# Activation transposes moved from the TensorEngine to DMA transposes on the SP queue, with a two-slot staging buffer and rotating DMA semaphores

A Trainium2 kernel in raw Bass for eight cores, reviewed for correctness before it was run.

## The reference

~~~python
import jax, jax.numpy as jnp
from jax import lax
import numpy as np
D_MODEL = 1024
BATCH = 8
SEQ = 2048
DEPTH = 1
DEC_BATCH = 128
DEC_SEQ = 8
PAST_LEN = 16384
PAGE_SIZE = 128
MIX_WIDTH = D_MODEL
CONV_DIM = MIX_WIDTH // 2
CONV_GROUPS = 8
CONV_K = 3
HEADS_B = 8
HEAD_DIM_B = (MIX_WIDTH - CONV_DIM) // HEADS_B
CHUNK_DIM = HEADS_B * HEAD_DIM_B
CHUNK = 128
D_FF = ((8 * D_MODEL // 3 + 127) // 128) * 128
PLE_DIM = 256
IN_COLS = 3 * CONV_DIM + 2 * CHUNK_DIM
EPS = 1e-6
kernel_name = "hymba_conv_gmlp_macaron_step"
def rmsnorm(x, g):
    xf = x.astype(jnp.float32)
    y = xf * lax.rsqrt(jnp.mean(xf * xf, axis=-1, keepdims=True) + EPS)
    return (y * g.astype(jnp.float32)).astype(x.dtype)
def swiglu(x, w_gate, w_up, w_down):
    return (jax.nn.silu(x @ w_gate) * (x @ w_up)) @ w_down
def causal_dwconv(prev, z, w):
    L = z.shape[1]
    full = jnp.concatenate([prev, z], axis=1)
    y = sum(w[k] * full[:, k:k + L] for k in range(CONV_K))
    return y, full[:, full.shape[1] - (CONV_K - 1):]
def chunk_spatial_mix(v, w_s, b_s):
    B, L, H, D = v.shape
    n_chunks = -(-L // CHUNK)
    pad = n_chunks * CHUNK - L
    vp = jnp.pad(v, ((0, 0), (0, pad), (0, 0), (0, 0))).reshape(B, n_chunks, CHUNK, H, D)
    causal = jnp.tril(jnp.ones((CHUNK, CHUNK), dtype=bool))
    wm = jnp.where(causal[None], w_s, jnp.zeros_like(w_s))
    out = jnp.einsum('hts,bcshd->bcthd', wm, vp) + b_s.T[None, None, :, :, None]
    return out.reshape(B, n_chunks * CHUNK, H, D)[:, :L]
def layer(x, p_emb, conv_prev,
          ffn1_pre_g, ffn1_post_g, ffn1_w_gate, ffn1_w_up, ffn1_w_down,
          mix_pre_g, mix_post_g, w_in, conv_w, v_norm_g, w_s, b_s, out_g_a, out_g_b, w_out,
          ffn2_pre_g, ffn2_post_g, ffn2_w_gate, ffn2_w_up, ffn2_w_down,
          ple_w_gate, ple_w_proj, ple_post_g):
    B, L, _ = x.shape
    h = x + 0.5 * rmsnorm(swiglu(rmsnorm(x, ffn1_pre_g), ffn1_w_gate, ffn1_w_up, ffn1_w_down), ffn1_post_g)
    n = rmsnorm(h, mix_pre_g)
    proj = n @ w_in
    o = 0
    b_a = proj[..., o:o + CONV_DIM]; o += CONV_DIM
    c_a = proj[..., o:o + CONV_DIM]; o += CONV_DIM
    h_a = proj[..., o:o + CONV_DIM]; o += CONV_DIM
    u = proj[..., o:o + CHUNK_DIM]; o += CHUNK_DIM
    v = proj[..., o:o + CHUNK_DIM]
    conv_out, new_conv = causal_dwconv(conv_prev, c_a * h_a, conv_w)
    y_a = b_a * conv_out
    v_n = rmsnorm(v.reshape(B, L, HEADS_B, HEAD_DIM_B), v_norm_g)
    mixed = chunk_spatial_mix(v_n, w_s, b_s)
    y_b = (u.reshape(B, L, HEADS_B, HEAD_DIM_B) * mixed).reshape(B, L, CHUNK_DIM)
    n_cur = ((L - 1) % CHUNK) + 1
    v_cur = v_n[:, L - n_cur:]
    y = jnp.concatenate([rmsnorm(y_a, out_g_a), rmsnorm(y_b, out_g_b)], axis=-1) @ w_out
    h = h + rmsnorm(y, mix_post_g)
    h = h + 0.5 * rmsnorm(swiglu(rmsnorm(h, ffn2_pre_g), ffn2_w_gate, ffn2_w_up, ffn2_w_down), ffn2_post_g)
    gate = jax.nn.sigmoid(h @ ple_w_gate)
    h = h + rmsnorm(gate * (p_emb @ ple_w_proj), ple_post_g)
    return h, new_conv, v_cur
def setup_inputs(seed: int = 0) -> dict:
    key = jax.random.key(seed)
    ks = iter(jax.random.split(key, 40))
    f32 = jnp.float32
    def nrm(shape, scale):
        return jax.random.normal(next(ks), shape, f32) * scale
    def gain(shape):
        return 1.0 + 0.05 * jax.random.normal(next(ks), shape, f32)
    d = {}
    d["x_prompt"] = nrm((BATCH, SEQ, D_MODEL), 1.0)
    d["x_sample"] = nrm((DEC_BATCH, DEC_SEQ, D_MODEL), 1.0)
    d["p_prompt"] = nrm((DEPTH, BATCH, SEQ, PLE_DIM), 1.0)
    d["p_sample"] = nrm((DEPTH, DEC_BATCH, DEC_SEQ, PLE_DIM), 1.0)
    d["state_conv"] = nrm((DEPTH, DEC_BATCH, CONV_K - 1, CONV_DIM), 1.0)
    d["ffn1_pre_g"] = gain((DEPTH, D_MODEL))
    d["ffn1_post_g"] = gain((DEPTH, D_MODEL))
    d["ffn1_w_gate"] = nrm((DEPTH, D_MODEL, D_FF), D_MODEL ** -0.5)
    d["ffn1_w_up"] = nrm((DEPTH, D_MODEL, D_FF), D_MODEL ** -0.5)
    d["ffn1_w_down"] = nrm((DEPTH, D_FF, D_MODEL), D_FF ** -0.5)
    d["mix_pre_g"] = gain((DEPTH, D_MODEL))
    d["mix_post_g"] = gain((DEPTH, D_MODEL))
    d["w_in"] = nrm((DEPTH, D_MODEL, IN_COLS), D_MODEL ** -0.5)
    d["conv_w"] = nrm((DEPTH, CONV_K, CONV_DIM), CONV_K ** -0.5)
    d["v_norm_g"] = gain((DEPTH, HEADS_B, HEAD_DIM_B))
    d["w_s"] = nrm((DEPTH, HEADS_B, CHUNK, CHUNK), CHUNK ** -0.5)
    d["b_s"] = 1.0 + nrm((DEPTH, HEADS_B, CHUNK), 0.1)
    d["out_g_a"] = gain((DEPTH, CONV_DIM))
    d["out_g_b"] = gain((DEPTH, CHUNK_DIM))
    d["w_out"] = nrm((DEPTH, MIX_WIDTH, D_MODEL), MIX_WIDTH ** -0.5)
    d["ffn2_pre_g"] = gain((DEPTH, D_MODEL))
    d["ffn2_post_g"] = gain((DEPTH, D_MODEL))
    d["ffn2_w_gate"] = nrm((DEPTH, D_MODEL, D_FF), D_MODEL ** -0.5)
    d["ffn2_w_up"] = nrm((DEPTH, D_MODEL, D_FF), D_MODEL ** -0.5)
    d["ffn2_w_down"] = nrm((DEPTH, D_FF, D_MODEL), D_FF ** -0.5)
    d["ple_w_gate"] = nrm((DEPTH, D_MODEL, D_MODEL), D_MODEL ** -0.5)
    d["ple_w_proj"] = nrm((DEPTH, PLE_DIM, D_MODEL), PLE_DIM ** -0.5)
    d["ple_post_g"] = gain((DEPTH, D_MODEL))
    return d
def reference(x_prompt, x_sample, p_prompt, p_sample, state_conv,
              ffn1_pre_g, ffn1_post_g, ffn1_w_gate, ffn1_w_up, ffn1_w_down,
              mix_pre_g, mix_post_g, w_in, conv_w, v_norm_g, w_s, b_s, out_g_a, out_g_b, w_out,
              ffn2_pre_g, ffn2_post_g, ffn2_w_gate, ffn2_w_up, ffn2_w_down,
              ple_w_gate, ple_w_proj, ple_post_g):
    hp, hs = x_prompt, x_sample
    conv_p_list, conv_s_list, vp_list, vs_list = [], [], [], []
    for i in range(DEPTH):
        w = (ffn1_pre_g[i], ffn1_post_g[i], ffn1_w_gate[i], ffn1_w_up[i], ffn1_w_down[i],
             mix_pre_g[i], mix_post_g[i], w_in[i], conv_w[i], v_norm_g[i], w_s[i], b_s[i],
             out_g_a[i], out_g_b[i], w_out[i],
             ffn2_pre_g[i], ffn2_post_g[i], ffn2_w_gate[i], ffn2_w_up[i], ffn2_w_down[i],
             ple_w_gate[i], ple_w_proj[i], ple_post_g[i])
        zeros_prev = jnp.zeros((hp.shape[0], CONV_K - 1, CONV_DIM), hp.dtype)
        hp, conv_p, v_p = layer(hp, p_prompt[i], zeros_prev, *w)
        hs, conv_s, v_s = layer(hs, p_sample[i], state_conv[i].astype(hs.dtype), *w)
        conv_p_list.append(conv_p)
        conv_s_list.append(conv_s)
        vp_list.append(v_p)
        vs_list.append(v_s)
    new_conv_prompt = jnp.stack(conv_p_list)
    new_conv_sample = jnp.stack(conv_s_list)
    chunk_v_prompt = jnp.stack(vp_list)
    chunk_v_sample = jnp.stack(vs_list)
    return (hp, hs, new_conv_prompt, new_conv_sample, chunk_v_prompt, chunk_v_sample)
~~~

## The kernel before

This version passed the check below.

~~~python
import numpy as np
import concourse.bass as bass
import concourse.mybir as mybir
from concourse.bass_utils import run_bass_kernel_spmd
F32 = mybir.dt.float32
BF16 = mybir.dt.bfloat16
AF = mybir.ActivationFunctionType
ALU = mybir.AluOpType
AX = mybir.AxisListType
NCORES = 8
D = 1024
FF = 2816
NFF = 22
SEQ = 2048
NSAMP = 128
NTOK = SEQ + NSAMP
WMAX = 1152
PLE = 256
EPS = 1e-6
NSLOT = 8
SLOT_EL = 4096
NFILL = 44
BIGF = 13824
G1PRE, G1POST, GMPRE, GMPOST, G2PRE, G2POST, GPLE = range(7)
NGAIN = 7
CW, CGV, CGA, CGB = 0, 12, 16, 20
NGC = 24
_COLLECT = None
_USED = None
class Ev:
    __slots__ = ("sem", "val", "key", "idx")
    def __init__(self, sem, val, key, idx=None):
        self.sem, self.val, self.key, self.idx = sem, val, key, idx
def _flat(evs, out):
    for e in evs:
        if e is None:
            continue
        if isinstance(e, (list, tuple)):
            _flat(e, out)
        else:
            out.append(e)
    return out
class Eng:
    def __init__(self, nc, e, name):
        self.e, self.name = e, name
        self.sem = nc.alloc_semaphore("sem_" + name)
        self.n = 0
        self.idx = 0
        self.seen = {}
    def wait(self, *evs):
        best = {}
        for ev in _flat(evs, []):
            if ev.key not in best or best[ev.key].val < ev.val:
                best[ev.key] = ev
        for ev in best.values():
            if self.seen.get(ev.key, 0) >= ev.val:
                continue
            self.e.wait_ge(ev.sem, ev.val)
            self.seen[ev.key] = ev.val
            if _COLLECT is not None and ev.idx is not None:
                _COLLECT.add((ev.key, ev.idx))
    def mark(self, ins):
        self.idx += 1
        if _USED is not None and (self.name, self.idx) not in _USED:
            return Ev(self.sem, self.n, self.name, self.idx)
        self.n += 1
        ins.then_inc(self.sem, 1)
        return Ev(self.sem, self.n, self.name, self.idx)
class DmaSem:
    def __init__(self, nc, name):
        self.sem = nc.alloc_semaphore(name)
        self.name = name
        self.n = 0
    def add(self, ins):
        self.n += 16
        ins.then_inc(self.sem, 16)
        return Ev(self.sem, self.n, self.name)
class Bank:
    def __init__(self, ap):
        self.t = ap
        self.free = []
class Pass:
    def __init__(self, idx, rows, tiles, sample):
        self.idx, self.rows, self.tiles, self.sample = idx, rows, tiles, sample
        self.nb = len(rows)
    def blocks(self, ti):
        c0, w = self.tiles[ti]
        return list(range(c0 // 128, (c0 + w) // 128))
PASSES = [
    Pass(0, [128 * b for b in range(8)] + [SEQ], [(0, 384), (384, 384), (768, 384)], 8),
    Pass(1, [1024 + 128 * b for b in range(8)], [(0, 512), (512, 512)], None),
]
def build_program():
    nc = bass.Bass("TRN2", target_bir_lowering=False)
    def din(name, shape):
        return nc.dram_tensor(name, list(shape), F32, kind="ExternalInput").ap()
    def dout(name, shape):
        return nc.dram_tensor(name, list(shape), F32, kind="ExternalOutput").ap()
    x_d = din("x", [NTOK, D])
    pT_d = din("pT", [128, 2, NTOK])
    sc_d = din("sc", [128, 4, 32])
    gain_d = din("gain", [NGAIN, D])
    gcol_d = din("gcol", [128, NGC])
    gv_d = din("gv", [1, 512])
    w_d = din("w", [NFILL, 128, SLOT_EL])
    wsT_d = din("wsT", [128, 8, 128])
    wsS_d = din("wsS", [128, 8, 8])
    bs_d = din("bs", [2, 4, 128])
    y_d = dout("y", [NTOK, D])
    ncp_d = dout("ncp", [128, 8])
    ncs_d = dout("ncs", [128, 128])
    cvp_d = dout("cvp", [128, 512])
    cvs_d = dout("cvs", [128, 512])
    SP = Eng(nc, nc.sync, "sp")
    PE = Eng(nc, nc.tensor, "pe")
    ACT = Eng(nc, nc.scalar, "act")
    DVE = Eng(nc, nc.vector, "dve")
    POOL = Eng(nc, nc.gpsimd, "pool")
    h_t = nc.alloc_sbuf_tensor("h", [128, 9, D], F32)
    nT_t = nc.alloc_sbuf_tensor("nT", [128, 8, WMAX], BF16)
    big_t = nc.alloc_sbuf_tensor("big", [128, 2 * BIGF], BF16)
    ring_t = nc.alloc_sbuf_tensor("ring", [128, NSLOT, SLOT_EL], BF16)
    gain_t = nc.alloc_sbuf_tensor("gains", [128, 3, D], F32)
    zsc_t = nc.alloc_sbuf_tensor("zsc", [128, 2, D], F32)
    sg_t = nc.alloc_sbuf_tensor("sg", [128, 2, 512], F32)
    ident_t = nc.alloc_sbuf_tensor("ident", [128, 128], BF16)
    ones_t = nc.alloc_sbuf_tensor("ones", [128, 128], BF16)
    wmT_t = nc.alloc_sbuf_tensor("wmT", [128, 8, 128], BF16)
    wmTs_t = nc.alloc_sbuf_tensor("wmTs", [128, 8, 128], BF16)
    bbc_t = nc.alloc_sbuf_tensor("bbc", [128, 4, 128], F32)
    gc_t = nc.alloc_sbuf_tensor("gc", [128, NGC], F32)
    st_t = nc.alloc_sbuf_tensor("st", [128, 16, 4], F32)
    sv_t = nc.alloc_sbuf_tensor("sv", [128, 4, 3, 8], F32)
    carry_t = nc.alloc_sbuf_tensor("carry", [128, 4, 2], F32)
    sct_t = nc.alloc_sbuf_tensor("sct", [128, 4, 32], F32)
    ncv_t = nc.alloc_sbuf_tensor("ncv", [128, 4, 32], F32)
    bigf = big_t[:].bitcast(F32)
    hmid = big_t[:, 0:NFF * WMAX].rearrange("p (j s) -> p j s", j=NFF)
    ZR, YAB, MIXO = 0, 4608, 9216
    pT_v = bigf[:, 12672:12672 + 1152].bitcast(BF16).rearrange("p (k s) -> p k s", k=2)
    def nb(b, j0):
        return hmid[:, j0:j0 + 8, b * 128:(b + 1) * 128]
    def nbx(i):
        o = 8192 + 512 * (i % 8)
        return bigf[:, o:o + 512].bitcast(BF16).rearrange("p (k s) -> p k s", k=8)
    def gb(b):
        return zsc_t[:, 0, :] if b == 8 else bigf[:, 1024 * b:1024 * (b + 1)]
    ps = [nc.alloc_psum_tensor("ps%d" % i, [128, 1024], F32) for i in range(4)]
    banks = [Bank(ps[i // 2][:, 512 * (i % 2):512 * (i % 2) + 512]) for i in range(8)]
    rot = {"all": 0, "pair": 0, "tp": 0}
    def get_bank():
        b = banks[rot["all"] % 8]
        rot["all"] += 1
        assert b.free is not None
        PE.wait(b.free)
        b.free = None
        return b
    def get_tp():
        b = banks[6 + rot["tp"] % 2]
        rot["tp"] += 1
        assert b.free is not None
        PE.wait(b.free)
        b.free = None
        return b
    def get_pair():
        i = rot["pair"] % 3
        rot["pair"] += 1
        lo, hi = banks[2 * i], banks[2 * i + 1]
        assert lo.free is not None and hi.free is not None
        PE.wait(lo.free, hi.free)
        lo.free = hi.free = None
        return ps[i], lo, hi
    def mm_group(out_ap, pairs, wait=None):
        PE.wait(wait)
        n = len(pairs)
        ins = None
        for i, (l, r) in enumerate(pairs):
            ins = nc.tensor.matmul(out_ap, l, r, start=(i == 0), stop=(i == n - 1))
        return PE.mark(ins)
    def act(wait, **kw):
        ACT.wait(wait)
        return ACT.mark(nc.scalar.activation(**kw))
    def stt(wait, out, in0, scalar, in1, op0=ALU.mult, op1=ALU.mult):
        DVE.wait(wait)
        return DVE.mark(nc.vector.scalar_tensor_tensor(out=out, in0=in0, scalar=scalar, in1=in1, op0=op0, op1=op1))
    def tt(wait, out, in0, in1, op):
        DVE.wait(wait)
        return DVE.mark(nc.vector.tensor_tensor(out=out, in0=in0, in1=in1, op=op))
    def copy_v(wait, out, in_):
        DVE.wait(wait)
        return DVE.mark(nc.vector.tensor_copy(out, in_))
    slot_sem = [DmaSem(nc, "slot%d" % i) for i in range(NSLOT)]
    slot_rel = [None] * NSLOT
    fill_ev = {}
    wr = {"issued": 0, "used": 0}
    MAXFLY = 3
    FULL, HALF = SLOT_EL, SLOT_EL // 2
    FILL_W = [FULL] * 16 + [HALF] + [FULL] * 5 + [FULL] * 2 + [FULL] * 16 + [HALF] + [FULL] * 2 + [HALF]
    assert len(FILL_W) == NFILL
    def issue_next():
        f = wr["issued"]
        if f >= 2 * NFILL:
            return
        s = f % NSLOT
        POOL.wait(slot_rel[s], fill_ev.get(f - MAXFLY))
        ev = None
        for o in range(0, FILL_W[f % NFILL], HALF):
            ev = slot_sem[s].add(nc.gpsimd.dma_start(out=ring_t[:, s, o:o + HALF], in_=w_d[f % NFILL, :, o:o + HALF]))
        fill_ev[f] = ev
        wr["issued"] += 1
    def release(f, ev):
        slot_rel[f % NSLOT] = ev
        issue_next()
    def next_fill():
        f = wr["used"]
        wr["used"] += 1
        return f, fill_ev[f]
    def slot(f, kw, n):
        return ring_t[:, f % NSLOT, 0:kw * n].rearrange("p (k n) -> p k n", k=kw)
    gain_sem = [DmaSem(nc, "gain%d" % i) for i in range(3)]
    gain_ev = {}
    def gain_load(i, wait=None):
        if i >= 2 * NGAIN:
            return
        SP.wait(wait)
        gain_ev[i] = gain_sem[i % 3].add(nc.sync.dma_start(
            out=gain_t[:, i % 3, :], in_=gain_d[i % NGAIN:i % NGAIN + 1, :].broadcast_to([128, D])))
    def gain(i):
        return gain_t[:, i % 3, :]
    st_n = {"i": 0}
    def rstd_of(src, junk, wait, n, c=1.0):
        e = st_n["i"] % 16
        st_n["i"] += 1
        s = st_t[:, e, :]
        e1 = act(wait, out=junk, in_=src, func=AF.Square, accum_out=s[:, 0:1])
        e2 = act([e1], out=s[:, 1:2], in_=s[:, 0:1], func=AF.Ln, bias=c * EPS, scale=c / n)
        e3 = act([e2], out=s[:, 2:3], in_=s[:, 1:2], func=AF.Exp, scale=-0.5)
        return s[:, 2:3], e3
    tq = []
    nT_ev = {}
    def queue_T(b, src, wait):
        tq.append((b, src, wait))
    def emit_T(bank_of, on_act=True):
        b, src, wait = tq.pop(0)
        bank = bank_of()
        o = bank.t.bitcast(BF16).rearrange("p (k s) -> p k s", k=8)
        PE.wait(wait, ev_ident)
        ins = None
        for k in range(8):
            ins = nc.tensor.transpose(o[:, k, :], src[:, k, :], ident_t[:])
        ev = PE.mark(ins)
        dst = nT_t[:, :, b * 128:(b + 1) * 128]
        if on_act:
            e = act([ev], out=dst, in_=o, func=AF.Copy)
        else:
            e = copy_v([ev], dst, o)
        bank.free = e
        nT_ev[b] = e
        return ev
    h_ev = {}
    def pre(b, gi, dst, junk_wait=None):
        r, e3 = rstd_of(h_t[:, b, :], dst, [h_ev[b], junk_wait], D)
        e = stt([e3, gain_ev[gi]], dst, h_t[:, b, :].rearrange("p (k s) -> p k s", k=8), r,
                gain(gi).rearrange("p (k s) -> p k s", k=8))
        return e
    pc = {"ev": None}
    def pchain(ins):
        pc["ev"] = POOL.mark(ins)
        POOL.wait(pc["ev"])
        return pc["ev"]
    identf = bigf[:, 5952:6080]
    mask_v = bigf[:, 5696:5824]
    mbd_v = bigf[:, 5824:5952]
    pchain(nc.gpsimd.memset(identf, 0.0))
    ev_if = pchain(nc.gpsimd.affine_select(out=identf, in_=identf, compare_op=ALU.not_equal, fill=1.0, base=0,
                                           pattern=[[-1, 128]], channel_multiplier=1))
    for _ in range(3):
        issue_next()
    h_sem = [DmaSem(nc, "h%d" % b) for b in range(9)]
    def x_load(P, b, wait=None):
        SP.wait(wait)
        h_ev[b] = h_sem[b].add(nc.sync.dma_start(out=h_t[:, b, :], in_=x_d[P.rows[b]:P.rows[b] + 128, :]))
    x_load(PASSES[0], 0)
    gain_load(0)
    for b in range(1, 9):
        x_load(PASSES[0], b)
    c_sem = DmaSem(nc, "consts")
    wst_v = bigf[:, 4608:5632].rearrange("p (h s) -> p h s", h=8)
    wss_v = bigf[:, 5632:5696].rearrange("p (h s) -> p h s", h=8)
    c_sem.add(nc.sync.dma_start(out=gc_t[:], in_=gcol_d))
    c_sem.add(nc.sync.dma_start(out=wst_v, in_=wsT_d))
    c_sem.add(nc.sync.dma_start(out=wss_v, in_=wsS_d))
    c_sem.add(nc.sync.dma_start(out=sct_t[:], in_=sc_d))
    for hf in range(2):
        ev_c = c_sem.add(nc.sync.dma_start(out=bbc_t[64 * hf:64 * hf + 64, :, :],
                                           in_=bs_d[hf:hf + 1, :, :].broadcast_to([64, 4, 128])))
    gain_load(1)
    gain_load(2)
    ev_ident = copy_v([ev_if], ident_t[:], identf)
    pchain(nc.gpsimd.memset(ones_t[:], 1.0 / 512.0))
    pchain(nc.gpsimd.memset(mask_v, 1.0))
    pchain(nc.gpsimd.affine_select(out=mask_v, in_=mask_v, compare_op=ALU.is_ge, fill=0.0, base=0,
                                   pattern=[[1, 128]], channel_multiplier=-1))
    mbd3 = mbd_v.rearrange("p (q s) -> p q s", q=16)
    pchain(nc.gpsimd.memset(mbd_v, 1.0))
    pchain(nc.gpsimd.affine_select(out=mbd3, in_=mbd3, compare_op=ALU.is_ge, fill=0.0, base=0,
                                   pattern=[[-8, 16], [0, 8]], channel_multiplier=1))
    pchain(nc.gpsimd.affine_select(out=mbd3, in_=mbd3, compare_op=ALU.is_ge, fill=0.0, base=7,
                                   pattern=[[8, 16], [0, 8]], channel_multiplier=-1))
    pchain(nc.gpsimd.affine_select(out=mbd_v, in_=mbd_v, compare_op=ALU.is_ge, fill=0.0, base=0,
                                   pattern=[[1, 128]], channel_multiplier=-1))
    ev_pc = pchain(nc.gpsimd.memset(carry_t[:], 0.0))
    while wr["issued"] < NSLOT:
        issue_next()
    const = {}
    def late_consts():
        const["wm"] = tt([ev_pc, ev_c], wmT_t[:], wst_v, mask_v.unsqueeze(1).broadcast_to([128, 8, 128]), ALU.mult)
        const["wms"] = tt([ev_pc, ev_c], wmTs_t[:].rearrange("p h (q t) -> p h q t", q=16),
                          wss_v.unsqueeze(2).broadcast_to([128, 8, 16, 8]),
                          mbd3.unsqueeze(1).broadcast_to([128, 8, 16, 8]), ALU.mult)
    def gcol(i):
        return gc_t[:, i:i + 1]
    sg_free = [None, None]
    sgc = {"i": 0}
    hm = {"ev": None}
    def gu_unit(P, f, fev, j0, ti, guard):
        c0, w = P.tiles[ti]
        cols = slice(c0, c0 + w)
        sv = ring_t[:, f % NSLOT, :]
        wg = sv[:, 0:2048].rearrange("p (k n) -> p k n", k=8)
        wu = sv[:, 2048:4096].rearrange("p (k n) -> p k n", k=8)
        evl = None
        for jj in range(2):
            j = j0 + jj
            js = slice(jj * 128, (jj + 1) * 128)
            bg = get_bank()
            evg = mm_group(bg.t[:, 0:w], [(wg[:, k, js], nT_t[:, k, cols]) for k in range(8)],
                           wait=[fev, [nT_ev[b] for b in P.blocks(ti)]])
            bu = get_bank()
            evl = mm_group(bu.t[:, 0:w], [(wu[:, k, js], nT_t[:, k, cols]) for k in range(8)])
            si = sgc["i"] % 2
            sgc["i"] += 1
            ev_s = act([evg, sg_free[si]], out=sg_t[:, si, 0:w], in_=bg.t[:, 0:w], func=AF.Silu)
            bg.free = ev_s
            hm["ev"] = tt([ev_s, evl, guard(j)], hmid[:, j, cols], bu.t[:, 0:w], sg_t[:, si, 0:w], ALU.mult)
            bu.free = hm["ev"]
            sg_free[si] = hm["ev"]
        return evl
    def gu_stage(P, heads, guard, after_first=None):
        hd = [next_fill() for _ in range(heads)]
        evl = None
        nt = len(P.tiles)
        for ti in range(nt):
            while any(b not in nT_ev for b in P.blocks(ti)):
                emit_T(get_bank)
            for s, (f, fev) in enumerate(hd):
                if s == heads - 1 and ti + 1 < nt:
                    while tq and tq[0][0] in P.blocks(ti + 1):
                        emit_T(get_bank)
                evl = gu_unit(P, f, fev, 2 * s, ti, guard)
                if ti == 0 and s == 0 and after_first is not None:
                    after_first()
                if ti == nt - 1:
                    release(f, evl)
        assert not tq
        for s in range(heads, NFF // 2):
            f, fev = next_fill()
            for ti in range(nt):
                evl = gu_unit(P, f, fev, 2 * s, ti, guard)
            release(f, evl)
    zfree = [None, None]
    def post_stat(b, pair, ev, c, j0):
        pt, lo, hi = pair
        return rstd_of(pt[:].rearrange("p (k s) -> p k s", k=8), nb(b, j0), [ev], D, c)
    def post_apply(b, pair, st, gi):
        pt, lo, hi = pair
        zi = b % 2
        r, e3 = st
        e = stt([e3, gain_ev[gi], zfree[zi]], zsc_t[:, zi, :], pt[:], r, gain(gi))
        lo.free = hi.free = e
        h_ev[b] = zfree[zi] = tt([e], h_t[:, b, :], h_t[:, b, :], zsc_t[:, zi, :], ALU.add)
        return e
    def proj_block(P, b, nk, lhs, per, fl, wait, release_as_used):
        pair = get_pair()
        pt, lo, hi = pair
        PE.wait(wait)
        ins = None
        if release_as_used:
            for k in range(nk):
                f, fev = fl[k // per]
                PE.wait(fev)
                sv = slot(f, per, 1024) if (k // per) * per + per <= nk else slot(f, nk - (k // per) * per, 1024)
                for o, half in ((lo, 0), (hi, 1)):
                    ins = nc.tensor.matmul(o.t, lhs(k), sv[:, k % per, half * 512:half * 512 + 512],
                                           start=(k == 0), stop=(k == nk - 1))
                if k % per == per - 1 or k == nk - 1:
                    ev = PE.mark(ins)
                    release(f, ev)
            return pair, ev
        for o, half in ((lo, 0), (hi, 1)):
            for k in range(nk):
                f, fev = fl[k // per]
                PE.wait(fev)
                sv = ring_t[:, f % NSLOT, (k % per) * 1024 + half * 512:(k % per) * 1024 + half * 512 + 512]
                ins = nc.tensor.matmul(o.t, lhs(k), sv, start=(k == 0), stop=(k == nk - 1))
        return pair, PE.mark(ins)
    def tok_stage(P, nk, nfl, lhs, wait, gpost, c, lag, j0, pre_fn, hooks=None):
        fl = [next_fill() for _ in range(nfl)]
        pend = None
        for b in range(P.nb):
            last = b == P.nb - 1
            pair, ev = proj_block(P, b, nk, lambda k, b=b: lhs(b, k), 4, fl, wait(b), last)
            if hooks and b in hooks:
                hooks[b]()
            st = post_stat(b, pair, ev, c, j0)
            while tq and tq[0][0] <= b - lag:
                emit_T(get_tp)
            e = post_apply(b, pair, st, gpost)
            if lag == 1:
                pre_fn(b, ev)
            else:
                if pend is not None:
                    pre_fn(*pend)
                pend = (b, ev)
        if pend is not None:
            pre_fn(*pend)
        return e
    vo_sem = DmaSem(nc, "vo")
    gv_sem = DmaSem(nc, "gv")
    o_sem = DmaSem(nc, "small")
    cnt = {"sq": 0, "v": 0, "vn": 0}
    carry = {"ev": ev_pc}
    def mixer(P):
        nt = len(P.tiles)
        wm = max(w for _, w in P.tiles)
        zt = [bigf[:, ZR + i * 4 * (wm + 2):ZR + (i + 1) * 4 * (wm + 2)].rearrange("p (c s) -> p c s", c=4)
              for i in range(2)]
        zs = bigf[:, ZR + 3088:ZR + 3728].rearrange("p (c q s) -> p c q s", c=4, q=16)
        yab = bigf[:, YAB:YAB + 4 * WMAX].rearrange("p (c s) -> p c s", c=4)
        mixo = bigf[:, MIXO:MIXO + 4 * WMAX].rearrange("p (c s) -> p c s", c=4)
        vn = [bigf[:, ZR + 256 * i:ZR + 256 * (i + 1)].bitcast(BF16) for i in range(8)]
        sq = [bigf[:, ZR + 2048 + 256 * i:ZR + 2304 + 256 * i].bitcast(BF16) for i in range(4)]
        gvb = bigf[:, ZR + 3072:ZR + 3584]
        vout = bigf[:, ZR + 3584:ZR + 4096]
        sqv = [sg_t[:, i, :] for i in range(2)]
        fC, evC = next_fill()
        fH, evH = next_fill()
        def proj(f, fev, ti, c):
            c0, w = P.tiles[ti]
            b = get_bank()
            sv = slot(f, 8, 512)
            ev = mm_group(b.t[:, 0:w], [(sv[:, k, c * 128:(c + 1) * 128], nT_t[:, k, c0:c0 + w]) for k in range(8)],
                          wait=[fev, [nT_ev[x] for x in P.blocks(ti)]])
            return b, ev
        def parts(ti):
            c0, w = P.tiles[ti]
            smp = P.sample is not None and P.sample in P.blocks(ti)
            return c0, w, (w - 128 if smp else w), smp
        conv_ev = {}
        ev_zi = None
        e_carry = carry["ev"]
        evl = None
        for ti in range(nt):
            c0, w, wp, smp = parts(ti)
            z = zt[ti % 2]
            if ti == 0:
                ev_zi = copy_v([e_carry, ev_pc], z[:, :, 0:2], carry_t[:])
            if smp:
                ev_zs = copy_v([ev_c], zs[:, :, :, 0:2], sct_t[:].rearrange("p c (q s) -> p c q s", q=16))
            ca = []
            for c in range(4):
                b, evl = proj(fC, evC, ti, c)
                e = act([evl, conv_ev.get(ti - 2)], out=z[:, c, 2:2 + wp], in_=b.t[:, 0:wp], func=AF.Copy)
                if smp:
                    e = act(None, out=zs[:, c, :, 2:10], in_=b.t[:, wp:w].rearrange("p (q s) -> p q s", q=16),
                            func=AF.Copy)
                b.free = e
                ca.append(e)
            if ti == nt - 1:
                release(fC, evl)
            zev = []
            for c in range(4):
                b, evl = proj(fH, evH, ti, c)
                e = tt([evl, ca[c]], z[:, c, 2:2 + wp], b.t[:, 0:wp], z[:, c, 2:2 + wp], ALU.mult)
                if smp:
                    zv = zs[:, c, :, 2:10]
                    e = tt(None, zv, b.t[:, wp:w].rearrange("p (q s) -> p q s", q=16), zv, ALU.mult)
                b.free = e
                zev.append(e)
            if ti == nt - 1:
                release(fH, evl)
            if ti == 0:
                while tq:
                    ev_T = emit_T(get_bank)
            if ti + 1 < nt:
                ev_zi2 = copy_v([zev[3], conv_ev.get(ti - 1)], zt[(ti + 1) % 2][:, :, 0:2], z[:, :, wp:wp + 2])
            else:
                e_carry = copy_v([zev[3]], carry_t[:], z[:, :, wp:wp + 2])
            ce = []
            for c in range(4):
                e = act([zev[c], ev_zi, ev_T], out=yab[:, c, c0:c0 + wp], in_=z[:, c, 2:2 + wp], func=AF.Copy,
                        scale=gcol(CW + 8 + c))
                if smp:
                    e = act(None, out=yab[:, c, c0 + wp:c0 + w].rearrange("p (q s) -> p q s", q=16),
                            in_=zs[:, c, :, 2:10], func=AF.Copy, scale=gcol(CW + 8 + c))
                ce.append(e)
            for sh, kk in ((1, 1), (2, 0)):
                for c in range(4):
                    o = yab[:, c, c0:c0 + wp]
                    e = stt([ce[c], ev_zi], o, z[:, c, 2 - sh:2 - sh + wp], gcol(CW + kk * 4 + c), o,
                            ALU.mult, ALU.add)
                    if smp:
                        o = yab[:, c, c0 + wp:c0 + w].rearrange("p (q s) -> p q s", q=16)
                        e = stt([ev_zs], o, zs[:, c, :, 2 - sh:10 - sh], gcol(CW + kk * 4 + c), o, ALU.mult, ALU.add)
                    ce[c] = e
            conv_ev[ti] = ce
            if smp:
                e_ncv = copy_v([zev], ncv_t[:].rearrange("p c (q s) -> p c q s", q=16), zs[:, :, :, 8:10])
                SP.wait(e_ncv)
                o_sem.add(nc.sync.dma_start(out=ncs_d, in_=ncv_t[:].rearrange("p c s -> p (c s)")))
            if ti + 1 < nt:
                ev_zi = ev_zi2
        carry["ev"] = e_carry
        conv_all = [conv_ev[nt - 1], e_carry]
        if P.sample is not None:
            conv_all.append(e_ncv)
        if P.idx == 1:
            SP.wait(e_carry)
            o_sem.add(nc.sync.dma_start(out=ncp_d, in_=carry_t[:].rearrange("p c s -> p (c s)")))
        SP.wait(conv_all)
        ev_gv = gv_sem.add(nc.sync.dma_start(out=gvb, in_=gv_d.broadcast_to([128, 512])))
        fV, evV = next_fill()
        fB, evB = next_fill()
        fU, evU = next_fill()
        sq_free = [conv_all] * 4
        sqv_free = [None, None]
        vn_free = [None] * 8
        rs_free = zfree
        out_blk = P.sample if P.sample is not None else 7
        vo_ev = {"ev": None}
        y_ev = {}
        stat_pend = []
        norm_ev = {}
        def square(src, w, ev):
            i = cnt["sq"] % 4
            cnt["sq"] += 1
            e = act([ev, sq_free[i]], out=sq[i][:, 0:w], in_=src, func=AF.Square)
            return i, e
        def stat(sqs, w, bank_of=get_bank):
            bank = bank_of()
            for c, (i, e) in enumerate(sqs):
                PE.wait(e)
                ins = nc.tensor.matmul(bank.t[:, 0:w], ones_t[:], sq[i][:, 0:w], start=(c == 0), stop=(c == 3))
                sq_free[i] = PE.mark(ins)
            return bank, sq_free[i]
        def rstd_bc(bank, ev, dst, w, wait):
            e1 = act([ev, wait], out=dst[:, 0:w], in_=bank.t[:, 0:w], func=AF.Ln, bias=EPS, scale=1.0)
            bank.free = e1
            return act([e1], out=dst[:, 0:w], in_=dst[:, 0:w], func=AF.Exp, scale=-0.5)
        def vblock(b, vslots, prev):
            bank = get_bank()
            sv = slot(fV, 8, 512)
            ev = mm_group(bank.t, [(nT_t[:, k, b * 128:(b + 1) * 128], sv[:, k, :]) for k in range(8)],
                          wait=[evV, nT_ev[b]])
            i = cnt["v"] % 4
            qi = cnt["v"] % 2
            cnt["v"] += 1
            s = sv_t[:, i, :, :]
            e1 = act([ev, sqv_free[qi]], out=sqv[qi], in_=bank.t, func=AF.Square)
            DVE.wait(e1)
            e2 = DVE.mark(nc.vector.tensor_reduce(out=s[:, 0, :], in_=sqv[qi].rearrange("p (h d) -> p h d", h=8),
                                                  axis=AX.X, op=ALU.add))
            sqv_free[qi] = e2
            e3 = act([e2], out=s[:, 1, :], in_=s[:, 0, :], func=AF.Ln, bias=EPS, scale=1.0 / 64.0)
            e4 = act([e3], out=s[:, 2, :], in_=s[:, 1, :], func=AF.Exp, scale=-0.5)
            return b, bank, s, e4, ev
        def vfinish(b, bank, s, e4, ev):
            k = cnt["vn"] % 8
            cnt["vn"] += 1
            rb = s[:, 2, :].unsqueeze(2).broadcast_to([128, 8, 64])
            src = bank.t.rearrange("p (h d) -> p h d", h=8)
            e = tt([e4, vn_free[k], conv_all], vn[k].rearrange("p (h d) -> p h d", h=8), src, rb, ALU.mult)
            if b == out_blk:
                e5 = tt(None, vout.rearrange("p (h d) -> p h d", h=8), src, rb, ALU.mult)
                bank.free = e5
                e6 = tt([e5, ev_gv], vout, vout, gvb, ALU.mult)
                SP.wait(e6)
                vo_ev["ev"] = vo_sem.add(nc.sync.dma_start(out=cvs_d if P.sample is not None else cvp_d, in_=vout))
            else:
                bank.free = e
            return k, e
        def norm_tile(ti, bank_of=get_bank):
            c0, w = P.tiles[ti]
            par = ti % 2
            ra, rb = zsc_t[:, par, 0:512], zsc_t[:, par, 512:1024]
            ya, yb, ev_u = y_ev[ti]
            e_b = rstd_bc(*stat(yb, w, bank_of), rb, w, rs_free[par])
            e = None
            for c in range(8):
                src = yab[:, c, c0:c0 + w] if c < 4 else mixo[:, c - 4, c0:c0 + w]
                e = stt([ya if c < 4 else e_b, ev_u], nT_t[:, c, c0:c0 + w], src, gcol(CGA + c if c < 4 else CGB + c - 4),
                        (ra if c < 4 else rb)[:, 0:w])
            rs_free[par] = e
            for b in P.blocks(ti):
                norm_ev[b] = e
        for ti in range(nt):
            c0, w, wp, smp = parts(ti)
            blks = P.blocks(ti)
            vs = []
            prev = None
            for b in blks:
                cur = vblock(b, vs, prev)
                if prev is not None:
                    vs.append(vfinish(*prev))
                prev = cur
            vs.append(vfinish(*prev))
            if ti == nt - 1:
                release(fV, prev[4])
            if ti >= 1:
                norm_tile(ti - 1)
            sqa = []
            for c in range(4):
                b, evl = proj(fB, evB, ti, c)
                y = yab[:, c, c0:c0 + w]
                e = tt([evl], y, b.t[:, 0:w], y, ALU.mult)
                b.free = e
                sqa.append(square(y, w, e))
            if ti == nt - 1:
                release(fB, evl)
            for c in range(4):
                bank = get_bank()
                ins = None
                for i, b in enumerate(blks):
                    k, e = vs[i]
                    PE.wait(e, const["wms"] if b == P.sample else const["wm"])
                    wmx = wmTs_t if b == P.sample else wmT_t
                    for half in range(2):
                        hh = 2 * c + half
                        ins = nc.tensor.matmul(bank.t[64 * half:64 * half + 64, i * 128:(i + 1) * 128],
                                               vn[k][:, hh * 64:(hh + 1) * 64], wmx[:, hh, :], start=True, stop=True)
                evm = PE.mark(ins)
                npb = wp // 128
                e = stt([evm, ev_c], mixo[:, c, c0:c0 + wp].rearrange("p (n s) -> p n s", n=npb),
                        bank.t[:, 0:wp].rearrange("p (n s) -> p n s", n=npb), gcol(CGV + c),
                        bbc_t[:, c, :].unsqueeze(1).broadcast_to([128, npb, 128]), ALU.mult, ALU.add)
                if smp:
                    e = stt(None, mixo[:, c, c0 + wp:c0 + w].rearrange("p (q s) -> p q s", q=16),
                            bank.t[:, wp:w].rearrange("p (q s) -> p q s", q=16), gcol(CGV + c),
                            bbc_t[:, c, 0:8].unsqueeze(1).broadcast_to([128, 16, 8]), ALU.mult, ALU.add)
                bank.free = e
                mix_e = e
            for k, _ in vs:
                vn_free[k] = evm
            e_a = rstd_bc(*stat(sqa, w), zsc_t[:, ti % 2, 0:512], w, rs_free[ti % 2])
            sqb = []
            for c in range(4):
                b, evl = proj(fU, evU, ti, c)
                y = mixo[:, c, c0:c0 + w]
                e = tt([evl, mix_e], y, b.t[:, 0:w], y, ALU.mult)
                b.free = e
                sqb.append(square(y, w, e))
            y_ev[ti] = (e_a, sqb, evl)
        release(fU, evl)
        def tail():
            norm_tile(nt - 1, get_tp)
        return norm_ev, tail, vo_ev["ev"]
    pt_sem = DmaSem(nc, "pT")
    y_sem = [DmaSem(nc, "y%d" % b) for b in range(9)]
    out_ev = {}
    def ple(P, N, base, pT_ev, groups):
        fg = [next_fill() for _ in range(2)]
        fp, evp = next_fill()
        nxt = {"x": [], "stt": None}
        def xchain(blks):
            for b in blks:
                if N is not None and b < N.nb:
                    e = pre(b, base + NGAIN, nbx(b))
                    queue_T(b, nbx(b), e)
        prevg = []
        for gi, grp in enumerate(groups):
            lastg = gi == len(groups) - 1
            sig = {}
            for b in grp:
                while tq and b not in nT_ev:
                    emit_T(get_tp)
                pair, ev = proj_block(P, b, 8, lambda k, b=b: nT_t[:, k, b * 128:(b + 1) * 128], 4, fg, [nT_ev[b]],
                                      lastg and b == grp[-1])
                pt, lo, hi = pair
                e = act([ev, gb_guard(b)], out=gb(b), in_=pt[:], func=AF.Sigmoid)
                lo.free = hi.free = e
                sig[b] = e
                if gi == 0 and b == grp[-1]:
                    while tq:
                        emit_T(get_tp)
                del nT_ev[b]
            if N is not None:
                while tq:
                    emit_T(get_tp, on_act=False)
            zev = {}
            for b in grp:
                pair = get_pair()
                pt, lo, hi = pair
                PE.wait(evp, pT_ev)
                ins = None
                for o, half in ((lo, 0), (hi, 1)):
                    for k in range(2):
                        sv = ring_t[:, fp % NSLOT, k * 1024 + half * 512:k * 1024 + half * 512 + 512]
                        ins = nc.tensor.matmul(o.t, pT_v[:, k, b * 128:(b + 1) * 128], sv, start=(k == 0), stop=(k == 1))
                ev = PE.mark(ins)
                zev[b] = tt([ev, sig[b]], gb(b), pt[:], gb(b), ALU.mult)
                lo.free = hi.free = zev[b]
                if lastg and b == grp[-1]:
                    release(fp, ev)
            xchain(prevg)
            st = {}
            for b in grp:
                st[b] = rstd_of(gb(b), sg_t[:].rearrange("p a s -> p (a s)"), [zev[b]], D)
            for b in grp:
                r, e3 = st[b]
                e = stt([e3, gain_ev[base + GPLE]], gb(b), gb(b), r, gain(base + GPLE))
                nxt["stt"] = e
                e = tt([e], gb(b), gb(b), h_t[:, b, :], ALU.add)
                SP.wait(e)
                out_ev[b] = y_sem[b].add(nc.sync.dma_start(out=y_d[P.rows[b]:P.rows[b] + 128, :], in_=gb(b)))
                if N is not None and b < N.nb:
                    x_load(N, b, [e])
            prevg = grp
        gain_load(base + GPLE + 3, [nxt["stt"]])
        xchain(prevg)
    guards = {"gb8": None}
    def gb_guard(b):
        return guards["gb8"] if b == 8 else None
    x_T = {}
    def first_norms(blks):
        for b in blks:
            e = pre(b, 0, nbx(b), x_T.get(b - 8))
            queue_T(b, nbx(b), e)
    first_norms(range(3))
    for b in range(3):
        x_T[b] = emit_T(get_bank, on_act=False)
    first_norms(range(3, 6))
    def rest_of_start():
        first_norms(range(6, 9))
        late_consts()
    for P in PASSES:
        base = P.idx * NGAIN
        N = PASSES[P.idx + 1] if P.idx == 0 else None
        def guard1(j, P=P):
            if P.idx == 0:
                return None
            lo, hi = j * 576 // 1024, (j * 576 + 575) // 1024
            return [out_ev.get(x) for x in range(lo, hi + 1) if x < 8]
        def guard_none(j):
            return None
        gu_stage(P, 2 if P.idx == 0 else 4, guard1, rest_of_start if P.idx == 0 else None)
        hm1 = hm["ev"]
        gain_load(base + GMPOST, [hm1])
        def pre_mid(gi, j0):
            def f(b, ev_d):
                e = pre(b, gi, nb(b, j0), ev_d)
                queue_T(b, nb(b, j0), e)
                last_pre["ev"] = e
            return f
        last_pre = {"ev": None}
        nT_ev.clear()
        tok_stage(P, NFF, 6, lambda b, k: hmid[:, k, b * 128:(b + 1) * 128], lambda b: [hm["ev"]],
                  base + G1POST, 4.0, 1, 14, pre_mid(base + GMPRE, 14))
        gain_load(base + G2PRE, [last_pre["ev"]])
        gain_load(base + G2POST, [last_pre["ev"]])
        norm_ev, tail, vo_last = mixer(P)
        ACT.wait(vo_last)
        nT_ev.clear()
        tok_stage(P, 8, 2, lambda b, k: nT_t[:, k, b * 128:(b + 1) * 128], lambda b: [norm_ev[b]],
                  base + GMPOST, 1.0, 3, 0, pre_mid(base + G2PRE, 0), {0: tail})
        gain_load(base + GPLE, [last_pre["ev"]])
        gain_load(base + NGAIN, [last_pre["ev"]])
        POOL.wait(vo_last, last_pre["ev"])
        w = P.tiles[-1][0] + P.tiles[-1][1]
        pT_ev = None
        for i, r0 in enumerate(sorted(set([P.rows[0]] + ([P.rows[8]] if P.nb == 9 else [])))):
            n = 1024 if i == 0 else 128
            pT_ev = pt_sem.add(nc.gpsimd.dma_start(out=pT_v[:, :, i * 1024:i * 1024 + n], in_=pT_d[:, :, r0:r0 + n]))
        gu_stage(P, 3, guard_none, None)
        def cast(b, ev_d):
            e = copy_v([h_ev[b], ev_d], nb(b, 14), h_t[:, b, :].rearrange("p (k s) -> p k s", k=8))
            queue_T(b, nb(b, 14), e)
        nT_ev.clear()
        tok_stage(P, NFF, 6, lambda b, k: hmid[:, k, b * 128:(b + 1) * 128], lambda b: [hm["ev"]],
                  base + G2POST, 4.0, 1, 14, cast)
        gain_load(base + NGAIN + 1, [h_ev[P.nb - 1]])
        guards["gb8"] = h_ev[P.nb - 1]
        groups = [[0, 1, 2], [3, 4, 5], [6, 7, 8]] if P.nb == 9 else [[0, 1, 2], [3, 4, 5], [6], [7]]
        ple(P, N, base, pT_ev, groups)
        if P.nb == 9:
            zfree[0] = out_ev[8]
    for ds in [o_sem, vo_sem] + y_sem:
        SP.wait(Ev(ds.sem, ds.n, ds.name))
    assert wr["used"] == 2 * NFILL and wr["issued"] == 2 * NFILL
    return nc
def build_two_pass():
    global _COLLECT, _USED
    _COLLECT, _USED = set(), None
    build_program()
    _USED, _COLLECT = _COLLECT, None
    try:
        return build_program()
    finally:
        _USED = None
_CACHE = {}
def kernel(**inputs):
    f32 = np.float32
    g = lambda k: np.asarray(inputs[k], dtype=f32)
    xp, xsm = g("x_prompt"), g("x_sample")
    pp, psm = g("p_prompt")[0], g("p_sample")[0]
    scv = g("state_conv")[0]
    def cols(v, n):
        return v.reshape(n, 128).T
    gcol = np.concatenate([cols(g("conv_w")[0], 12), cols(g("v_norm_g")[0], 4), cols(g("out_g_a")[0], 4),
                           cols(g("out_g_b")[0], 4)], axis=1)
    gain = np.stack([g("ffn1_pre_g")[0], g("ffn1_post_g")[0], g("mix_pre_g")[0], g("mix_post_g")[0],
                     g("ffn2_pre_g")[0], g("ffn2_post_g")[0], g("ple_post_g")[0]])
    W = np.zeros((NFILL, 128, SLOT_EL), f32)
    def kp(w):
        return w.reshape(w.shape[0] // 128, 128, w.shape[1]).transpose(1, 0, 2)
    def put(f, a):
        W[f, :, 0:a.shape[1] * a.shape[2]] = a.reshape(128, -1)
    def put_gu(f, wg, wu):
        a, b = kp(wg), kp(wu)
        for s in range(11):
            W[f + s, :, 0:2048] = a[:, :, s * 256:(s + 1) * 256].reshape(128, 2048)
            W[f + s, :, 2048:4096] = b[:, :, s * 256:(s + 1) * 256].reshape(128, 2048)
    def put_k4(f, w):
        a = kp(w)
        for s in range(0, a.shape[1], 4):
            put(f + s // 4, a[:, s:s + 4, :])
    put_gu(0, g("ffn1_w_gate")[0], g("ffn1_w_up")[0])
    put_k4(11, g("ffn1_w_down")[0])
    win = kp(g("w_in")[0])
    for i, blk in enumerate([1, 2, 4, 0, 3]):
        put(17 + i, win[:, :, blk * 512:(blk + 1) * 512])
    put_k4(22, g("w_out")[0])
    put_gu(24, g("ffn2_w_gate")[0], g("ffn2_w_up")[0])
    put_k4(35, g("ffn2_w_down")[0])
    put_k4(41, g("ple_w_gate")[0])
    put(43, kp(g("ple_w_proj")[0]))
    ws = g("w_s")[0]
    shared = {
        "gain": gain, "gcol": gcol, "gv": g("v_norm_g")[0].reshape(1, 512), "w": W,
        "wsT": ws.transpose(2, 0, 1),
        "wsS": np.tile(ws[:, 0:8, 0:8].transpose(2, 0, 1), (16, 1, 1)),
        "bs": g("b_s")[0].reshape(4, 2, 128).transpose(1, 0, 2),
    }
    shared = {k: np.ascontiguousarray(v, dtype=f32) for k, v in shared.items()}
    in_maps = []
    for c in range(NCORES):
        m = dict(shared)
        m["x"] = np.ascontiguousarray(np.concatenate([xp[c], xsm[16 * c:16 * c + 16].reshape(128, D)], axis=0))
        p = np.concatenate([pp[c], psm[16 * c:16 * c + 16].reshape(128, PLE)], axis=0)
        m["pT"] = np.ascontiguousarray(p.T.reshape(2, 128, NTOK).transpose(1, 0, 2))
        s = scv[16 * c:16 * c + 16].reshape(16, 2, 4, 128)
        m["sc"] = np.ascontiguousarray(s.transpose(3, 2, 0, 1).reshape(128, 4, 32))
        in_maps.append(m)
    if "nc" not in _CACHE:
        _CACHE["nc"] = build_two_pass()
    res = run_bass_kernel_spmd(_CACHE["nc"], in_maps, core_ids=list(range(NCORES)))
    R = res.results
    y_prompt = np.stack([np.asarray(R[c]["y"])[:SEQ] for c in range(NCORES)]).astype(f32)
    y_sample = np.concatenate([np.asarray(R[c]["y"])[SEQ:].reshape(16, 8, D) for c in range(NCORES)]).astype(f32)
    ncp = np.stack([np.asarray(R[c]["ncp"]).reshape(128, 4, 2).transpose(2, 1, 0).reshape(2, 512)
                    for c in range(NCORES)])[None].astype(f32)
    ncs = np.concatenate([np.asarray(R[c]["ncs"]).reshape(128, 4, 16, 2).transpose(2, 3, 1, 0).reshape(16, 2, 512)
                          for c in range(NCORES)])[None].astype(f32)
    cvp = np.stack([np.asarray(R[c]["cvp"]).reshape(128, 8, 64) for c in range(NCORES)])[None].astype(f32)
    cvs = np.concatenate([np.asarray(R[c]["cvs"]).reshape(16, 8, 8, 64) for c in range(NCORES)])[None].astype(f32)
    return (y_prompt, y_sample, ncp, ncs, cvp, cvs)
~~~

## The change

The change takes the eight-transposes-per-block work off the TensorEngine, along with the PSUM bank and the evacuation copy that each block needed. `emit_T` now issues one 2-byte DMA transpose per 128-token block from the SP queue, straight from the bf16 block into `nT_t`. A dense two-slot ring `nbr_t` replaces the strided `nb(b, j0)` slices as the source, and `nbr_ev` holds back reuse of a slot until its DMA has landed. Four rotating semaphores report completion to the matmuls.

~~~diff
--- before.py
+++ after.py
@@ -139,8 +139,15 @@
     ZR, YAB, MIXO = 0, 4608, 9216
     pT_v = bigf[:, 12672:12672 + 1152].bitcast(BF16).rearrange("p (k s) -> p k s", k=2)
     def nb(b, j0):
         return hmid[:, j0:j0 + 8, b * 128:(b + 1) * 128]
+    nbr_t = nc.alloc_sbuf_tensor("nbr", [128, 2, 8, 128], BF16)
+    nbr_ev = [None, None]
+    nbr_n = {"i": 0}
+    def nbr():
+        i = nbr_n["i"] % 2
+        nbr_n["i"] += 1
+        return i, nbr_t[:, i, :, :]
     def nbx(i):
         o = 8192 + 512 * (i % 8)
         return bigf[:, o:o + 512].bitcast(BF16).rearrange("p (k s) -> p k s", k=8)
     def gb(b):
@@ -237,27 +244,23 @@
         e3 = act([e2], out=s[:, 2:3], in_=s[:, 1:2], func=AF.Exp, scale=-0.5)
         return s[:, 2:3], e3
     tq = []
     nT_ev = {}
-    def queue_T(b, src, wait):
-        tq.append((b, src, wait))
+    def queue_T(b, src, wait, ri=None):
+        tq.append((b, src, wait, ri))
+    t_sem = [DmaSem(nc, "t%d" % i) for i in range(4)]
+    t_n = {"i": 0}
     def emit_T(bank_of, on_act=True):
-        b, src, wait = tq.pop(0)
-        bank = bank_of()
-        o = bank.t.bitcast(BF16).rearrange("p (k s) -> p k s", k=8)
-        PE.wait(wait, ev_ident)
-        ins = None
-        for k in range(8):
-            ins = nc.tensor.transpose(o[:, k, :], src[:, k, :], ident_t[:])
-        ev = PE.mark(ins)
-        dst = nT_t[:, :, b * 128:(b + 1) * 128]
-        if on_act:
-            e = act([ev], out=dst, in_=o, func=AF.Copy)
-        else:
-            e = copy_v([ev], dst, o)
-        bank.free = e
+        b, src, wait, ri = tq.pop(0)
+        SP.wait(wait)
+        i = t_n["i"] % 4
+        t_n["i"] += 1
+        e = t_sem[i].add(nc.sync.dma_start(out=nT_t[:, :, b * 128:(b + 1) * 128],
+                                           in_=src, transpose=True))
         nT_ev[b] = e
-        return ev
+        if ri is not None:
+            nbr_ev[ri] = e
+        return e
     h_ev = {}
     def pre(b, gi, dst, junk_wait=None):
         r, e3 = rstd_of(h_t[:, b, :], dst, [h_ev[b], junk_wait], D)
         e = stt([e3, gain_ev[gi]], dst, h_t[:, b, :].rearrange("p (k s) -> p k s", k=8), r,
@@ -756,10 +759,11 @@
         hm1 = hm["ev"]
         gain_load(base + GMPOST, [hm1])
         def pre_mid(gi, j0):
             def f(b, ev_d):
-                e = pre(b, gi, nb(b, j0), ev_d)
-                queue_T(b, nb(b, j0), e)
+                ri, dst = nbr()
+                e = pre(b, gi, dst, [ev_d, nbr_ev[ri]])
+                queue_T(b, dst, e, ri)
                 last_pre["ev"] = e
             return f
         last_pre = {"ev": None}
         nT_ev.clear()
@@ -781,10 +785,11 @@
             n = 1024 if i == 0 else 128
             pT_ev = pt_sem.add(nc.gpsimd.dma_start(out=pT_v[:, :, i * 1024:i * 1024 + n], in_=pT_d[:, :, r0:r0 + n]))
         gu_stage(P, 3, guard_none, None)
         def cast(b, ev_d):
-            e = copy_v([h_ev[b], ev_d], nb(b, 14), h_t[:, b, :].rearrange("p (k s) -> p k s", k=8))
-            queue_T(b, nb(b, 14), e)
+            ri, dst = nbr()
+            e = copy_v([h_ev[b], ev_d, nbr_ev[ri]], dst, h_t[:, b, :].rearrange("p (k s) -> p k s", k=8))
+            queue_T(b, dst, e, ri)
         nT_ev.clear()
         tok_stage(P, NFF, 6, lambda b, k: hmid[:, k, b * 128:(b + 1) * 128], lambda b: [hm["ev"]],
                   base + G2POST, 4.0, 1, 14, cast)
         gain_load(base + NGAIN + 1, [h_ev[P.nb - 1]])
~~~

## The check

The check is the build for the chip, then a run in the instruction-level simulator with its race detector on. The run must end, and the outputs must be finite and agree with the reference within bounds. The ways it can end:

A. it passes
B. a data race: two accesses to the same memory (SBUF, PSUM or DRAM) that nothing orders, a PSUM bank conflict among them
C. a semaphore race: a wait that different increments can meet, or an increment or clear that is not ordered with a wait and can change what the wait sees
D. deadlock or hang: instructions wait on each other for ever, whether the build finds the cycle, the simulator stops, or the run times out
E. NaN or inf turns up in an output or on the way
F. wrong values: finite, but they differ from the reference by more than the check allows
G. a read of memory that was never written or still holds another tile's data, or an access out of bounds
H. the build refuses the kernel: no space, an operand or instruction that the hardware rules do not allow, or a check of the builder such as low-precision accumulation
I. the chip stops the program with an error

## The review, before the run

**SBUF space (least trusted).** The change adds `nbr_t = nc.alloc_sbuf_tensor("nbr", [128, 2, 8, 128], BF16)`, which is 2·8·128·2 = 4096 bytes per partition. Nothing is removed; `ident` stays although no transpose uses it now.

The tensors already there, in bytes per partition:
- `h` 36864, `nT` 18432, `big` 55296, `ring` 65536: 176128 together.
- `gains` 12288, `zsc` 8192, `sg` 4096: running total 200704.
- `ident` and `ones` 512, `wmT` and `wmTs` 4096, `bbc` 2048: running total 207360.
- `gc` 96, `st` 256, `sv` 384, `carry` 32, `sct` 512, `ncv` 512: running total 209152.

With `nbr` the total is 213248. The Trainium skill's SBUF page gives 224 KiB active less 16 KiB of DMA-descriptor scratch, which is 212992. The old kernel had 3840 bytes spare, so the new tensor overshoots by 256. Any constants the builder keeps in SBUF make this worse. The allocation should be refused before any instruction is simulated.

**Operand form of the transpose.** Both `out` and `in_` are `[128, 8, 128]`. Reversing the dims, `out[p,k,s] = in[s,k,p]`, is the wanted result. The dtype is bf16, the destination is SBUF, the issuer is HWDGE, and block offsets are 256 bytes. Whether the builder accepts a three-dim transposing pattern is not shown, which is a second way to be refused.

**`nbr` slot reuse.** `nbr_ev[ri]` is set only when `emit_T` runs, not when the block is queued.
- Lag 1 (both down projections): block b−1 is emitted before `pre_fn(b)`, so block b−2, whose slot block b reuses, was emitted an iteration earlier. Safe.
- Lag 3 (`w_out`): inside the loop, T(b−3) is emitted before `pre_fn(b-1)`. Safe.
- Lag 3, after the loop: `pre_fn(*pend)` prepares the last block L in the slot of L−2, which is still in `tq`. `nbr_ev` holds the event of L−4, so L−2 is overwritten.

The following `gain_load(base + GPLE, [last_pre["ev"]])` makes SP wait for that overwrite before T(L−2) is issued. That gives no race but deterministic wrong data. Block 6 in pass 0 receives block 8's columns, and block 5 in pass 1 receives block 7's. If the build succeeds, FFN2 is wrong for those tokens.

**`t_sem` rotation.** Four semaphores serve up to nine blocks. Through `nbr`, T(b+4) follows T(b) by the slot waits. At the start, the sources are eight `nbx` slots. T(4) shares `t_sem[0]` with T(0), and SP waits only for `pre(4)`, not for T(0). PE's wait for 16 can be fed by increments of both DMAs. The skill's DMA page describes exactly this partial-count hazard for two DMAs in flight on one semaphore.

**Writes into `nT_t`.** PE program order no longer protects the destination, but the source event does:
- In the `tok_stage` calls, `pre` or `cast` waits on `ev_d` for that block.
- In PLE, `h_ev[b]` comes from an `x_load` that follows the sigmoid of the same block.

Safe.

**`nbx` against `hmid`.** Units with j ≥ 14 run after PE has waited on every block's `nT_ev`, and DVE waits on `evl`. `first_norms(8)` waits on `x_T[0]`, which is now the DMA event. Safe.

**Mixer guard.** `ev_T` is now a DMA event, and its source `pre` already waited for the last projection. `tq` still holds the last block there, so `ev_T` is defined. Safe.

**Deadlock.** Every wait names an event emitted earlier in program order, and SP stays acyclic.

**PSUM.** Fewer banks are taken, and no `free` list is left as `None`. Safe.

**Numerics.** A bf16 transpose moves bits only. No never-written bytes are read.

Chances: A 3%, B 3%, C 9%, D 1%, E 1%, F 10%, G 1%, H 71%, I 1%.

Forecast: H

## The result

The version was refused by the build.

~~~text
AssertionError: ran out of SBUF while allocating tensor nbr (dt.bfloat16[128, 2, 8, 128]); need 4096B, have 3680B (base=225664, top=229344)
  line 869, in kernel: _CACHE["nc"] = build_two_pass()
  line 808, in build_two_pass: build_program()
  line 143, in build_program: nbr_t = nc.alloc_sbuf_tensor("nbr", [128, 2, 8, 128], BF16)
~~~

## Why

The allocation that fails is `nbr_t = nc.alloc_sbuf_tensor("nbr", [128, 2, 8, 128], BF16)`. It asks for 2·8·128 elements of 2 bytes, 4096 bytes in each partition, and the change gives nothing back.

The tool reports `need 4096B, have 3680B (base=225664, top=229344)`. The difference top − base is 3680, so the request is 416 bytes too large.

The base follows closely from the code. The tensors allocated before `nbr` sum to 209152 bytes per partition. Adding the 16384 bytes of descriptor scratch named on the Trainium skill's SBUF page gives 225536, which is 128 below the reported base. The reported top is 32 below 224 KiB (229376). Those 160 bytes explain why there was less room than the 3840 bytes that 212992 − 209152 suggests. What they hold is not shown.

The assertion is raised on line 143, in the first `build_program()` of `build_two_pass`, before the kernel's code issues any engine instruction.

No repair is shown. A small one that the code supports, not run, frees 512 bytes by dropping `ncv_t` and keeping its data in `sct_t`.
- Both are `[128, 4, 32]` in F32.
- `sct_t` is read once, by the copy whose event is `ev_zs`, in the tile that holds the sample block.
- The copy behind `e_ncv` comes later on the same engine, after the `stt([ev_zs], ...)` calls have waited for that read.
- The room becomes 3680 + 512 = 4192, which covers 4096.

Dropping `ident_t` instead frees only 256 bytes, which is not enough alone. Cutting `nbr_t` to one slot would fit, but it makes the slot reuse described below worse.

Going back to `nb(b, j0)` as the source would also remove the request. However, `yab` overlaps the `nb` rows of several blocks. The mixer, for one, would have to write `yab` only after every block's transpose has read them; `ple` also writes `nbx` over those rows. This is not run either.

The `ncv_t` repair cures only the space. By reading, at least two further faults remain, both not run:
- In the lag-3 `tok_stage`, the closing `pre_fn(*pend)` writes the slot of a block two earlier that is still in `tq`. `tok_stage` would have to emit that transpose first.
- `t_sem` has four semaphores, and at the start T(4) can share one with an unfinished T(0).

The new `emit_T`, `queue_T` and `nbr_ev` lines have nothing to do with this refusal. The evidence does not settle whether the builder accepts the three-dim `transpose=True` operand, because no transpose was built.

## On a chip

The build produced no program, so nothing reached a chip. If the tensor were placed at the reported base anyway, it would end at 225664 + 4096 = 229760, which is 384 bytes beyond the 224 KiB of active SRAM. The skill's SBUF page calls that range an unbacked address hole on this chip, so the limit is physical, but what an access there does is not shown.

## The review in hindsight

The review named the failing line and the right letter. The deciding step was adding up every earlier `alloc_sbuf_tensor` to 209152 bytes and comparing the total with the usable SBUF, instead of judging 4 KiB to be small.

Its margin was close but not exact. It gave an overshoot of 256 bytes where the tool shows 416, and it allowed for more with "Any constants the builder keeps in SBUF make this worse." The extra 160 bytes do exist, though the message does not say that they are constants.

Its other suspicions were neither confirmed nor refuted, because the build stopped first. These are the three-dim transpose operand, the overwritten `nbr` slot at the end of the lag-3 stage, and the semaphore shared by T(0) and T(4).

## What to carry to other kernels

When a change adds an on-chip tensor to a kernel that allocates by hand, add up the per-partition bytes of all allocations before tracing any ordering. On trn2 start from 224 KiB less 16 KiB of descriptor scratch, and expect slightly less: here another 160 bytes were gone. A kernel whose earlier version built may still have less room than one small staging buffer needs.
